# A change to a kernel

A Trainium2 kernel in raw Bass. Each change is traced through the code before it is run; then its result is given, and at the end why.

## The inputs

From the reference program:

~~~python
D_MODEL = 1024
BATCH = 1
SEQ = 1024
DEPTH = 1
CHUNK = 64
D_MIX = D_MODEL
RWKV_HEADS = 8
RWKV_HEAD_DIM = 64
RWKV_WIDTH = RWKV_HEADS * RWKV_HEAD_DIM
DECAY_RANK = 64
A_RANK = 64
GATE_RANK = 128
GN_EPS = 64e-5
ATTN_HEADS = 8
ATTN_HEAD_DIM = 64
ATTN_WIDTH = ATTN_HEADS * ATTN_HEAD_DIM
IDX_HEADS = 8
IDX_DIM = 64
MAX_TOPK = 256
Q_BLOCK = 64
REL_BUCKETS = 32
REL_MAX_DISTANCE = 128
D_FF = 4 * D_MODEL
PLE_DIM = 256
NORM_EPS = 1e-6
LN_EPS = 1e-6
NEG_INF = -1e30
RWKV_SPLITS = (RWKV_WIDTH, DECAY_RANK, RWKV_WIDTH, RWKV_WIDTH, A_RANK, GATE_RANK)
RWKV_COLS = sum(RWKV_SPLITS)
DSA_SPLITS = (ATTN_WIDTH, ATTN_WIDTH, ATTN_WIDTH, IDX_HEADS * IDX_DIM, IDX_DIM, IDX_HEADS)
DSA_COLS = sum(DSA_SPLITS)
IN_COLS = RWKV_COLS + DSA_COLS
kernel_name = 'hybrid_rwkv7_dsa_stream_block'
_drawn_inputs = setup_inputs
def setup_inputs(seed: int = 0) -> dict:
    key = jax.random.key(seed)
    ks = iter(jax.random.split(key, 32))
    nrm = lambda shape, s: jax.random.normal(next(ks), shape, jnp.float32) * s
    gain = lambda shape: 1.0 + nrm(shape, 0.05)
    H, N = RWKV_HEADS, RWKV_HEAD_DIM
    return {
        'x': nrm((BATCH, SEQ, D_MODEL), 1.0),
        'p': nrm((DEPTH, BATCH, SEQ, PLE_DIM), 1.0),
        'w_in': nrm((DEPTH, D_MODEL, IN_COLS), D_MODEL ** -0.5),
        'shift_mu': jax.random.uniform(next(ks), (DEPTH, RWKV_COLS), jnp.float32),
        'rwkv_w0': nrm((DEPTH, RWKV_WIDTH), 1.0) - 1.0,
        'rwkv_w2': nrm((DEPTH, DECAY_RANK, RWKV_WIDTH), 0.5 * DECAY_RANK ** -0.5),
        'rwkv_a0': nrm((DEPTH, RWKV_WIDTH), 0.1),
        'rwkv_a2': nrm((DEPTH, A_RANK, RWKV_WIDTH), 0.5 * A_RANK ** -0.5),
        'rwkv_g2': nrm((DEPTH, GATE_RANK, RWKV_WIDTH), GATE_RANK ** -0.5),
        'rwkv_k_k': 0.85 + nrm((DEPTH, RWKV_WIDTH), 0.05),
        'rwkv_k_a': 1.0 + nrm((DEPTH, RWKV_WIDTH), 0.05),
        'rwkv_r_k': nrm((DEPTH, H, N), 0.1),
        'rwkv_ln_g': gain((DEPTH, RWKV_WIDTH)),
        'rwkv_ln_b': nrm((DEPTH, RWKV_WIDTH), 0.02),
        'idx_k_ln_g': gain((DEPTH, IDX_DIM)),
        'idx_k_ln_b': nrm((DEPTH, IDX_DIM), 0.02),
        'rel_bias': nrm((REL_BUCKETS, ATTN_HEADS), 0.5),
        'w_out': nrm((DEPTH, D_MIX, D_MODEL), D_MIX ** -0.5),
        'w_ffn1': nrm((DEPTH, D_MODEL, D_FF), D_MODEL ** -0.5),
        'w_ffn2': nrm((DEPTH, D_FF, D_MODEL), D_FF ** -0.5),
        'w_ple': nrm((DEPTH, PLE_DIM, D_MODEL), PLE_DIM ** -0.5),
        'w_ple_gate': nrm((DEPTH, D_MODEL, D_MODEL), D_MODEL ** -0.5),
        'norm_mix_pre': gain((DEPTH, D_MODEL)),
        'norm_mix_post': gain((DEPTH, D_MODEL)),
        'norm_ffn_pre': gain((DEPTH, D_MODEL)),
        'norm_ffn_post': gain((DEPTH, D_MODEL)),
        'norm_ple_pre': gain((DEPTH, D_MODEL)),
        'norm_ple_post': gain((DEPTH, D_MODEL)),
    }
def setup_inputs(seed=0):
    import zlib
    import numpy as np
    out = dict(_drawn_inputs(seed))
    spreads = {}
    factors = {'rwkv_k_k': 19.687,
     'rwkv_ln_b': 4.167,
     'idx_k_ln_g': 2.935,
     'idx_k_ln_b': 19.26,
     'norm_ple_pre': 5.697}
    for name, (base, spread) in spreads.items():
        noise = np.random.default_rng([zlib.crc32(name.encode()), seed]).standard_normal(out[name].shape)
        drawn = base * np.exp(spread * noise) if base else spread * noise
        out[name] = __import__('jax').numpy.asarray(drawn.astype(out[name].dtype))
    for name, factor in factors.items():
        out[name] = (out[name] * factor).astype(out[name].dtype)
    return out
~~~

## The kernel

This version passes the check below. Parts that the changes do not touch are left out, as marked.

~~~python
from contextlib import ExitStack
import numpy as np
import concourse.bass as bass
from concourse import mybir
from concourse.alu_op_type import AluOpType as ALU
F32 = mybir.dt.float32
F32R = mybir.dt.float32r
U32 = mybir.dt.uint32
I32 = mybir.dt.int32
ACT = mybir.ActivationFunctionType
AX = mybir.AxisListType
P = 128
SEQ = 1024
D = 1024
KB = D // P
HALF = 512
NH = SEQ // HALF
# ... lines 18 to 21 left out
HEADS = 8
PAIRS = HEADS // 2
N = 64
# ... lines 25 to 34 left out
MIX_PRE, MIX_POST, FFN_PRE, FFN_POST, PLE_PRE, PLE_POST = range(6)
MU_R, MU_K, MU_V, W0, A0, K_K, K_A, R_K = range(8)
LEVELS = (1, 2, 4, 8, 16, 32)
CI = 0
# ... lines 39 to 50 left out
class Scope(ExitStack):
    made = 0
    def __init__(self, nc):
        super().__init__()
        self.nc = nc
        Scope.made += 1
        self.tag = Scope.made
        self.numbers = []
    def sb(self, name, shape, dtype):
        return self.enter_context(self.nc.sbuf_tensor(f"{name}_{self.tag}", shape, dtype))
    def pb(self, name, shape, dtype):
        return self.enter_context(self.nc.psum_tensor(f"{name}_{self.tag}", shape, dtype))
    def sem(self, name):
        if not self.numbers:
            self.callback(self.clear)
        got = self.enter_context(self.nc.semaphore(f"{name}_{self.tag}"))
        self.numbers.append(got.num)
        return got
# ... lines 69 to 75 left out
class Link:
    def __init__(self, eng, sem):
        self.eng, self.sem, self.done, self.base, self.n = eng, sem, 0, 0, 0
    def __call__(self, ins):
        self.n += 1
        ins.then_inc(self.sem, 1)
        self.eng.wait_ge(self.sem, self.base + self.n)
# ... lines 83 to 85 left out
    def leave(self, per, steps):
        assert self.n == per, (self.n, per)
        self.done += per * steps
        self.base, self.n = self.done, 0
def shape_constants():
    t = np.arange(P)
    same = (t[:, None] // CHUNK) == (t[None, :] // CHUNK)
    ident = np.eye(P)
# ... lines 94 to 102 left out
    table = np.concatenate([ident, ones2, strict, incl, strict, incl, low[0], *[x.T for x in low], swap, hind], 1)
# ... lines 104 to 106 left out
    for c in range(BVEC):
        rel = REL0 + c
        n = abs(rel)
        large = 8 + sum(n >= x for x in (12, 16, 23, 32, 46, 64, 91))
        onehot[(16 if rel > 0 else 0) + (n if n < 8 else large), c] = 1.0
    return table.astype(np.float32), causal.astype(np.float32), onehot.astype(np.float32)
def block_steps(eng, count):
    if count > 1:
        with eng.Fori(0, count // 2) as i:
            for u in range(2):
# ... lines 117 to 180 stand in the diff
        self.hi = [ctx.sb(f"{name}_hi{u}", [P, KB * P], F32R) for u in range(2)]
        self.lo = [ctx.sb(f"{name}_lo{u}", [P, KB * P], F32R) for u in range(2)]
        self.loaded = [ctx.sem(f"{name}_loaded{u}") for u in range(2)]
        self.rounded = ctx.sem(f"{name}_rounded")
        self.split = ctx.sem(f"{name}_split")
        self.multiplied = ctx.sem(f"{name}_multiplied")
    def credit_split(self, pool):
        pool.sem_inc(self.split, 2)
    def credit_multiplied(self, pe):
        pe.sem_inc(self.multiplied, 2)
    def load(self, sp, tile, j, u):
        sp.wait_ge(self.split, j + 1)
        sp.dma_start(self.raw[:, u, :], tile).then_inc(self.loaded[u], 16)
    def round(self, act, j, i, u):
        act.wait_ge(self.loaded[u], i * 16 + 16)
        act.wait_ge(self.multiplied, j + 1)
        act.activation(self.hi[u][:, :], self.raw[:, u, :], ACT.Copy).then_inc(self.rounded, 1)
# ... lines 198 to 203 stand in the diff
        for k in range(kblocks):
            col = slice(k * width + m * P, k * width + (m + 1) * P)
            pe.matmul(acc[:, cut], w.hi[u][:, col], hi[:, k, cut], start=(k == 0), stop=False)
            pe.matmul(acc[:, cut], w.hi[u][:, col], lo[:, k, cut], start=False, stop=False)
            last = pe.matmul(acc[:, cut], w.lo[u][:, col], hi[:, k, cut], start=False, stop=(k == kblocks - 1))
    return last
class Projection:
    def __init__(self, nc, ctx, io, zT, hi, lo, first, own_place=True):
        self.w = Weights(nc, ctx, "w_in")
        self.io, self.zT, self.h, self.first = io, zT, (hi, lo), first
        self.z = ctx.sb("z_out", [P, 2, SEQ], F32) if own_place else None
        self.acc = ctx.pb("z_acc", [P, 2, SEQ], F32)
        self.copied = ctx.sem("z_copied")
        self.stored = [ctx.sem(f"z_block_stored{u}") for u in range(2)]
    def start_loads(self, sp):
        for u in range(2):
            sp.sem_inc(self.stored[u], 16)
            self.w.load(sp, self.io["w_in"][self.first + u], u, u)
    def store(self, sp, j, u, more=True):
        if more:
            self.w.load(sp, self.io["w_in"][j + (self.first + 2)], j + 2, u)
# ... lines 225 to 229 left out
    def multiply(self, pe, j, u):
        pe.wait_ge(self.w.split, j + 3)
        pe.wait_ge(self.copied, j + 1)
        dense(pe, self.acc[:, u, :], self.w, u, *self.h, KB, P, 0).then_inc(self.w.multiplied, 1)
    def credit_copied(self, act):
        act.sem_inc(self.copied, 2)
    def copy(self, act, j, i, u):
        act.wait_ge(self.w.multiplied, j + 3)
        act.wait_ge(self.stored[u], i * 16 + 16)
        act.activation(self.z[:, u, :], self.acc[:, u, :], ACT.Copy).then_inc(self.copied, 1)
def load_x(nc, io, x):
    with Scope(nc) as ctx:
        loaded = ctx.sem("x_loaded")
        block = ctx.enter_context(nc.Block())
        @block.sync
        def _(sp):
            sp.dma_start(x[:, :, :], io["xT"]).then_inc(loaded, 16)
            sp.wait_ge(loaded, 16)
def ffn(nc, io, hi, lo, total):
    CB4 = 4
    CHUNKS = DFF // P // CB4
    UNITS = 2 * CB4
    with Scope(nc) as ctx:
        w = Weights(nc, ctx, "w_ffn")
        fh = ctx.sb("ffn_hi", [P, CB4, SEQ], F32R)
        fl = ctx.sb("ffn_lo", [P, CB4, SEQ], F32R)
        relu = ctx.sb("ffn_relu", [P, SEQ], F32)
        sq = ctx.sb("ffn_square", [P, SEQ], F32)
        acc = ctx.pb("ffn_acc", [P, 2, 2, SEQ], F32)
        read = ctx.sem("ffn_acc_read")
        chunk = ctx.sem("ffn_chunk_ready")
        own = ctx.sem("ffn_vector_own")
        cleared = ctx.sem("ffn_cleared")
        block = ctx.enter_context(nc.Block())
        @block.sync
        def _(sp):
            with sp.Fori(0, CHUNKS * UNITS // 2) as i:
                for u in range(2):
                    w.load(sp, io["w_ffn"][i * 2 + u], i * 2 + u, u)
        @block.scalar
        def _(act):
            with act.Fori(0, CHUNKS * UNITS // 2) as i:
                for u in range(2):
                    w.round(act, i * 2 + u, i, u)
        @block.gpsimd
        def _(pool):
            w.credit_split(pool)
            with pool.Fori(0, CHUNKS * UNITS // 2) as i:
                for u in range(2):
                    w.remainder(pool, i * 2 + u, u)
        @block.tensor
        def _(pe):
            w.credit_multiplied(pe)
            with pe.Fori(0, CHUNKS) as c:
                for n in range(UNITS):
                    j, u = c * UNITS + n, n % 2
                    pe.wait_ge(w.split, j + 3)
                    pe.wait_ge(read, j + 1)
# ... lines 288 to 297 stand in the diff
            link(dve.memset(total[:, :, :], 0.0))
            dve.sem_inc(read, 2)
            with dve.Fori(0, CHUNKS) as c:
                link.enter(c, 2 * CB4)
                for n in range(UNITS):
                    j, u = c * UNITS + n, n % 2
                    dve.wait_ge(w.multiplied, j + 3)
                    if n < CB4:
                        dve.tensor_scalar(relu[:, :], acc[:, u, 0, :], 0.0, None, ALU.max).then_inc(read, 1)
                        dve.wait_ge(read, j + 3)
                        link(dve.tensor_tensor(sq[:, :], relu[:, :], relu[:, :], ALU.mult))
                        link(dve.tensor_copy(fh[:, n, :], sq[:, :]))
                        dve.tensor_tensor(fl[:, n, :], sq[:, :], fh[:, n, :].bitcast(F32), ALU.subtract).then_inc(chunk, 1)
                        dve.wait_ge(chunk, c * CB4 + n + 1)
                    else:
                        m = 2 * (n - CB4)
                        dve.tensor_tensor(total[:, m:m + 2, :], total[:, m:m + 2, :], acc[:, u, :, :], ALU.add).then_inc(read, 1)
                        dve.wait_ge(read, j + 3)
                link.leave(2 * CB4, CHUNKS)
def dense_to(nc, src, hi, lo, out):
    with Scope(nc) as ctx:
        w = Weights(nc, ctx, "w_square")
        acc = ctx.pb("square_acc", [P, 2, SEQ], F32)
        copied = ctx.sem("square_copied")
        block = ctx.enter_context(nc.Block())
        @block.sync
        def _(sp):
            for j, i, u in block_steps(sp, KB):
                w.load(sp, src[j], j, u)
        @block.scalar
        def _(act):
            for j, i, u in block_steps(act, KB):
                w.round(act, j, i, u)
        @block.gpsimd
        def _(pool):
            w.credit_split(pool)
            for j, i, u in block_steps(pool, KB):
                w.remainder(pool, j, u)
        @block.tensor
        def _(pe):
            w.credit_multiplied(pe)
            for j, i, u in block_steps(pe, KB):
                pe.wait_ge(w.split, j + 3)
                pe.wait_ge(copied, j + 1)
                dense(pe, acc[:, u, :], w, u, hi, lo, KB, P, 0).then_inc(w.multiplied, 1)
        @block.vector
        def _(dve):
            dve.sem_inc(copied, 2)
            for j, i, u in block_steps(dve, KB):
                dve.wait_ge(w.multiplied, j + 3)
                dve.tensor_copy(out[:, j, :], acc[:, u, :]).then_inc(copied, 1)
def split_rows(nc, sources, hi, lo):
    blocks = len(sources)
    with Scope(nc) as ctx:
        raw = ctx.sb("rows_raw", [P, blocks, SEQ], F32)
        loaded = [ctx.sem(f"rows_loaded{k}") for k in range(blocks)]
        rounded = ctx.sem("rows_rounded")
        block = ctx.enter_context(nc.Block())
        @block.sync
        def _(sp):
            for k, src in enumerate(sources):
                to = raw[:, k, :]
                if len(src.shape) == 3:
                    to = to.rearrange("f (i t) -> f i t", i=TILES)
                sp.dma_start(to, src).then_inc(loaded[k], 16)
        @block.scalar
        def _(act):
            for k in range(blocks):
                act.wait_ge(loaded[k], 16)
                act.activation(hi[:, k, :], raw[:, k, :], ACT.Copy).then_inc(rounded, 1)
        @block.vector
        def _(dve):
            for k in range(blocks):
                dve.wait_ge(rounded, k + 1)
                dve.tensor_tensor(lo[:, k, :], raw[:, k, :], hi[:, k, :].bitcast(F32), ALU.subtract)
def per_layer(nc, io, hi, lo, out):
    PB = PLE // P
    with Scope(nc) as outer:
# ... lines 376 to 381 left out
        with Scope(nc) as ctx:
            w = Weights(nc, ctx, "w_gate")
            gate = ctx.sb("gate", [P, 2, SEQ], F32)
            acc = ctx.pb("gate_acc", [P, 2, 2, SEQ], F32)
# ... lines 386 to 389 left out
            def _(sp):
                for j in range(KB):
                    w.load(sp, io["w_gate"][j], j, j % 2)
            @block.scalar
            def _(act):
                w.round(act, 0, 0, 0)
                for j in range(KB):
                    if j + 1 < KB:
                        w.round(act, j + 1, (j + 1) // 2, (j + 1) % 2)
                    act.wait_ge(w.multiplied, j + 3)
                    if j >= 2:
                        act.wait_ge(read, j - 1)
                    act.activation(gate[:, j % 2, :], acc[:, j % 2, 0, :], ACT.Sigmoid).then_inc(gated, 1)
            @block.gpsimd
            def _(pool):
                w.credit_split(pool)
                for j in range(KB):
                    w.remainder(pool, j, j % 2)
            @block.tensor
            def _(pe):
                w.credit_multiplied(pe)
                for j in range(KB):
# ... lines 412 to 415 left out
                    col = slice(j * P, (j + 1) * P)
                    for h in range(NH):
                        cut = slice(h * HALF, (h + 1) * HALF)
# ... lines 419 to 422 left out
                    dense(pe, acc[:, u, 0, :], w, u, hi, lo, KB, P, 0).then_inc(w.multiplied, 1)
            @block.vector
            def _(dve):
                for j in range(KB):
                    dve.wait_ge(gated, j + 1)
                    dve.tensor_tensor(out[:, j, :], gate[:, j % 2, :], acc[:, j % 2, 1, :], ALU.mult).then_inc(read, 1)
A_T, R_T, B_T, K_T, V_T, BONUS, GATE = range(7)
def project_and_prepare(nc, io, zT, hi, lo, out, rw, ends):
    HEAD = PAIR_BLK + 3
    COUNT = KI_BLK + 1
    with Scope(nc) as ctx:
# ... lines 434 to 441 left out
        csum, before = ctx.sb("rate_sum", [P, SEQ], F32), ctx.sb("rate_sum_before", [P, SEQ], F32)
        e_c = ctx.sb("exp_c", [P, SEQ], F32)
        e_neg, e_before = rate, before
        kk, sq = ctx.sb("kk", [P, SEQ], F32), ctx.sb("kk_squared", [P, SEQ], F32)
        root, inv, mix = sq, sq, diff
# ... lines 447 to 455 left out
        own, low_rank, gates, summed, exped, squares, normed, rooted, shifted, done, stored, vmixed, copied = [
# ... lines 457 to 461 left out
        block = ctx.enter_context(nc.Block())
        def steps(eng):
# ... lines 464 to 468 left out
        def _(sp):
            proj.start_loads(sp)
            for dst, src in ((mu_wg, io["mu_wg"]), (same_head, io["table"][:, CB:CB + P])):
                sp.dma_start(dst[:, :], src).then_inc(ldw, 16)
# ... lines 473 to 491 left out
        def _(act):
            def copy(j, b, u):
                act.wait_ge(w.multiplied, j + 3)
                act.activation(z[b][:, 1:SEQ + 1], proj.acc[:, u, :], ACT.Copy).then_inc(proj.copied, 1)
            proj.credit_copied(act)
            w.round(act, 0, 0, 0)
            for j in range(HEAD):
# ... lines 499 to 502 left out
                if j == PAIR_BLK + 1:
                    act.wait_ge(mixed_wg, 2)
                    act.activation(wa[0:N, :], out[0:N, 0, :], ACT.Tanh).then_inc(acted_wg, 1)
                    act.activation(wa[N:P, :], out[N:P, 0, :], ACT.Copy).then_inc(acted_wg, 1)
                    act.activation(sg[:, :], out[:, 1, :], ACT.Sigmoid).then_inc(acted_wg, 1)
            for p, blocks, _, _ in steps(act):
# ... lines 509 to 513 left out
                act.activation(rate[:, :], ps_w[:, :], ACT.Sigmoid, bias=par[:, W0:W0 + 1]).then_inc(gates, 1)
                act.activation(a[:, :], ps_a[:, :], ACT.Sigmoid, bias=par[:, A0:A0 + 1]).then_inc(gates, 1)
                act.wait_ge(kk_ready, p + 1)
                act.activation(sq[:, :], kk[:, :], ACT.Square).then_inc(squares, 1)
                w.round(act, *blocks[2])
                act.wait_ge(summed, p * 2 + 1)
                copy_next(0)
                act.wait_ge(normed, p + 1)
                act.activation(root[:, :], ps_k[:, :], ACT.Sqrt).then_inc(rooted, 1)
                act.wait_ge(summed, p * 2 + 2)
                act.wait_ge(ends_stored, p * 16 + 16)
                act.activation(e_c[:, :], csum[:, :], ACT.Exp, scale=-KAPPA).then_inc(exped, 1)
                act.activation(e_neg[:, :], csum[:, :], ACT.Exp, scale=KAPPA).then_inc(exped, 1)
                act.activation(e_before[:, :], before[:, :], ACT.Exp, scale=-KAPPA).then_inc(exped, 1)
                act.wait_ge(low_rank, p * 3 + 3)
                act.wait_ge(stored, p * 112 + 112)
                act.activation(out[:, GATE, :], ps_g[:, :], ACT.Copy).then_inc(copied, 1)
# ... lines 531 to 544 left out
        def _(pe):
# ... lines 546 to 550 left out
            def both(ps, lhs, rhs):
                for h in range(NH):
                    cut = slice(h * HALF, (h + 1) * HALF)
# ... lines 554 to 643 left out
def rwkv_chunks(nc, io, rw, ends, y):
    G = 2
    QS = PAIRS // G
# ... lines 647 to 649 left out
    with Scope(nc) as ctx:
        tab = ctx.sb("shape_table", [P, CW], F32)
        ident = tab[:, CI:CI + P]
# ... lines 653 to 670 left out
        diag = per_group("chunk_diagonal", [P, 4, 2, P + N])
# ... lines 672 to 696 left out
        loaded = [[ctx.sem(f"factors_loaded{g}{u}") for u in range(2)] for g in range(G)]
        stored = [[ctx.sem(f"y_stored{g}{u}") for u in range(2)] for g in range(G)]
        block = ctx.enter_context(nc.Block())
# ... lines 700 to 717 left out
        def _(sp):
            def load(g, n, u):
# ... lines 720 to 855 left out
        def _(act):
            for q, lg, lu, g, tail, front in turns(act):
# ... lines 858 to 873 left out
                if front:
# ... lines 875 to 877 left out
                    for c in range(2):
                        rows = slice(c * N, (c + 1) * N)
                        src = b[0][rows, :].rearrange("p (x e k) -> p x e k", x=4, e=2)
# ... lines 881 to 913 left out
        def _(dve):
# ... lines 915 to 924 left out
            for q, lg, lu, g, tail, front in turns(dve):
# ... lines 926 to 930 left out
                def add(l):
                    if lg is None:
                        return
                    dve.wait_ge(s[lg]["level_sum"], lu[0] * LV + l + 1)
                    x = slice(0, 2) if l < LV - 1 else slice(1, 2)
                    dve.tensor_tensor(tt[lg][:, :, x, :], tt[lg][:, :, x, :], bank[lg][1][:, :].rearrange("p (e x t) -> p e x t", e=2, x=2)[:, :, x, :], ALU.add).then_inc(s[lg]["level_added"], 1)
# ... lines 937 to 1001 left out
def index_prepare(nc, io, zT, kiT, wi, near):
    with Scope(nc) as ctx:
        sk = nc.dram_tensor("bias_skewed", (HEADS, P * (BVEC + 1)), F32, kind="Internal").ap()
        ident = ctx.sb("identity", [P, P], F32)
        onehot = ctx.sb("bucket_onehot", [32, BVEC], F32)
        table = ctx.sb("bias_table", [32, HEADS, P], F32)
# ... lines 1008 to 1017 left out
        loaded, own, biased, bias_out, skewed, nearly, kt_done, kt_copied, rooted, twice_done, ki_done = [
            ctx.sem(n) for n in ("loaded", "own", "biased", "bias_out", "skewed", "near_loaded", "key_transposed",
                                 "key_copied", "rooted", "twice_done", "key_back")]
        block = ctx.enter_context(nc.Block())
        @block.sync
        def _(sp):
            for dst, src in ((ident, io["table"][:, CI:CI + P]), (onehot, io["onehot"]), (zki, zT[KI_BLK]), (idx_ln, io["idx_ln"])):
                sp.dma_start(dst[:, :], src).then_inc(loaded, 16)
            sp.dma_start(table[:, :, :], io["bias"]).then_inc(loaded, 16)
            sp.wait_ge(bias_out, HEADS)
            for h in range(HEADS):
                sp.dma_start(sk[h].rearrange("(r c) -> r c", c=BVEC + 1)[:, 0:BVEC], vec[:, h, :]).then_inc(skewed, 16)
            sp.wait_ge(skewed, 16 * HEADS)
            for h in range(HEADS):
                sp.dma_start(near[:, h, :], sk[h, P - 1:P - 1 + P * BVEC].rearrange("(r c) -> r c", c=BVEC)[:, 0:BWIN]).then_inc(nearly, 16)
            sp.wait_ge(nearly, 16 * HEADS)
# ... lines 1034 to 1048 left out
        def _(act):
            act.wait_ge(kt_copied, 2)
            act.activation(sd[:, :], mv[:, :, 1], ACT.Sqrt, bias=ln_eps[:, 0:1]).then_inc(rooted, 1)
# ... lines 1052 to 1076 left out
def values_by_time(nc, io, zT, va):
    with Scope(nc) as ctx:
        ident = ctx.sb("identity", [P, P], F32)
        zv = ctx.sb("z_values", [P, PAIRS, SEQ], F32)
        ps_v = ctx.pb("ps_values", [P, PAIRS, SEQ], F32)
        loaded = ctx.sem("loaded")
        v_done, v_copied = ctx.sem("v_done"), ctx.sem("v_copied")
        block = ctx.enter_context(nc.Block())
        @block.sync
        def _(sp):
            sp.dma_start(ident[:, :], io["table"][:, CI:CI + P]).then_inc(loaded, 16)
            sp.dma_start(zv[:, :, :], zT[AV_BLK:AV_BLK + PAIRS].rearrange("b f s -> f b s")).then_inc(loaded, 16)
        @block.tensor
        def _(pe):
            pe.wait_ge(loaded, 32)
            for p in range(PAIRS):
                for t in range(TILES):
                    last = pe.transpose(ps_v[:, p, t * P:(t + 1) * P], zv[:, p, t * P:(t + 1) * P], ident[:, :])
                last.then_inc(v_done, 1)
        @block.scalar
        def _(act):
            for p in range(0, PAIRS, 2):
                act.wait_ge(v_done, p + 1)
                act.activation(va[:, :, p, :], ps_v[:, p, :].rearrange("s (t f) -> s t f", t=TILES), ACT.Copy).then_inc(v_copied, 1)
        @block.vector
        def _(dve):
            for p in range(1, PAIRS, 2):
                dve.wait_ge(v_done, p + 1)
                dve.tensor_copy(va[:, :, p, :], ps_v[:, p, :].rearrange("s (t f) -> s t f", t=TILES)).then_inc(v_copied, 1)
def index_scores(nc, io, zT, kiT, wi, score, causal):
    tiles = list(range(FIRST, TILES))
    with Scope(nc) as ctx:
# ... lines 1109 to 1111 left out
        loaded = [ctx.sem(f"qi_loaded{u}") for u in range(2)]
        cl, multiplied, relued, summed, own = [ctx.sem(n) for n in ("causal_loaded", "multiplied", "relued", "summed", "own")]
        block = ctx.enter_context(nc.Block())
        @block.sync
        def _(sp):
            sp.dma_start(causal[:, :], io["causal"]).then_inc(cl, 16)
            for j, t in enumerate(tiles):
                if j >= 2:
                    sp.wait_ge(multiplied, (j - 1) * HEADS)
                sp.dma_start(qi[:, j % 2, :, :], zT[QI_BLK:QI_BLK + PAIRS, :, t * P:(t + 1) * P].rearrange("b f q -> f b q")).then_inc(loaded[j % 2], 16)
        @block.tensor
        def _(pe):
            for j, t in enumerate(tiles):
                keys = (t + 1) * P
                pe.wait_ge(loaded[j % 2], 16 * (j // 2 + 1))
                for h in range(HEADS):
# ... lines 1128 to 1130 left out
                    for c in range(0, keys, HALF):
                        cut = slice(c, min(c + HALF, keys))
# ... lines 1133 to 1135 left out
        def _(act):
            for j, t in enumerate(tiles):
                keys = (t + 1) * P
                for h in range(HEADS):
                    n = j * HEADS + h
                    act.wait_ge(multiplied, n + 1)
                    if n >= 2:
                        act.wait_ge(summed, n - 1)
                    act.activation(rl[:, n % 2, 0:keys], ps[:, n % 2, 0:keys], ACT.Relu, scale=IDX ** -0.5).then_inc(relued, 1)
# ... lines 1145 to 1161 left out
def project_and_select(nc, io, zT, hi, lo, score, mask, causal):
    tiles = list(range(FIRST, TILES))
    T = len(tiles)
    COUNT = ZBLKS - AV_BLK
    with Scope(nc) as ctx:
# ... lines 1167 to 1172 left out
        above, equal, rank, ones = [ctx.sb(n, [P, SEQ], F32) for n in ("above", "equal", "rank", "ones_row")]
        STEPS, BITS = COUNT // 2 - 1, 6
# ... lines 1175 to 1180 left out
        block = ctx.enter_context(nc.Block())
        @block.sync
        def _(sp):
            proj.start_loads(sp)
            for j, i, u in block_steps(sp, COUNT - 2):
                proj.store(sp, j, u)
            for j in (COUNT - 2, COUNT - 1):
                proj.store(sp, j, j % 2, more=False)
            proj.wait_stored(sp, COUNT - 1)
        @block.scalar
        def _(act):
            def counts(n):
                act.wait_ge(asked, n + 1)
                for t in shared:
                    j = t - FIRST
                    act.activation(signs[t][:, :], score[t][:, :], ACT.Sign, bias=minus[:, j:j + 1], accum_out=count[:, j:j + 1]).then_inc(counted, 1)
# ... lines 1197 to 1210 left out
        def _(pool):
            w.credit_split(pool)
            for j, i, u in block_steps(pool, COUNT):
                w.remainder(pool, j, u)
        @block.tensor
        def _(pe):
            w.credit_multiplied(pe)
            for j, i, u in block_steps(pe, COUNT):
                proj.multiply(pe, j, u)
# ... lines 1220 to 1278 left out
def attend(nc, io, zT, y, mask, va, near):
    UNITS = 2 * TILES
    with Scope(nc) as ctx:
        ident = ctx.sb("identity", [P, P], F32)
# ... lines 1283 to 1291 left out
        tot, inv = [ctx.sb(n, [P, 2, 2], F32) for n in ("row_sum", "inverse_sum")]
# ... lines 1293 to 1297 left out
        loaded, stored = [[ctx.sem(f"{n}{u}") for u in range(2)] for n in ("kq_loaded", "y_stored")]
# ... lines 1299 to 1302 left out
        block = ctx.enter_context(nc.Block())
# ... lines 1304 to 1308 left out
        def _(sp):
            sp.dma_start(ident[:, :], io["table"][:, CI:CI + P]).then_inc(il, 16)
            for u in range(2):
                sp.dma_start(qT[u][:, :], zT[Q_BLK + u]).then_inc(loaded[u], 16)
                sp.dma_start(kT[u][:, :], zT[AK_BLK + u]).then_inc(loaded[u], 16)
            for u in range(2):
                sp.wait_ge(done, TILES * (u + 3))
                sp.dma_start(y[u], yo[u][:, :]).then_inc(stored[u], 16)
                sp.dma_start(qT[u][:, :], zT[Q_BLK + 2 + u]).then_inc(loaded[u], 16)
                sp.dma_start(kT[u][:, :], zT[AK_BLK + 2 + u]).then_inc(loaded[u], 16)
# ... lines 1319 to 1324 left out
        def _(pool):
            for i, u, before, tiles in pairs(pool):
                for t in range(TILES):
                    keys, w = (t + 1) * P, min((t + 1) * P, BWIN)
                    for e in range(2):
                        pool.wait_ge(maxed, before + (2 * t + e + 1))
                        pool.sem_inc(wait_passed[1], 1)
                        pool.tensor_tensor(mh[e][:, BWIN - w:BWIN], mask[t][:, keys - w:keys], near[:, i * 4 + (2 * u + e), BWIN - w:BWIN], ALU.add).then_inc(biased, 1)
        @block.tensor
        def _(pe):
            pe.wait_ge(il, 16)
            for i, u, before, tiles in pairs(pe):
                def logits(n):
# ... lines 1338 to 1340 left out
                    for c in range(0, keys, HALF):
                        cut = slice(c, min(c + HALF, keys))
                        last = pe.matmul(ps_s[e][:, cut], qs[u][f, t * P:(t + 1) * P], kT[u][f, cut], start=True, stop=True)
                    last.then_inc(scored, 1)
                def turn_o(t):
                    pe.wait_ge(o_ready, tiles + (t + 1))
                    pe.transpose(ps_o[t % 2][:, P:2 * P], o[:, t % 2, :], ident[:, :]).then_inc(o_turned, 1)
                pe.wait_ge(scaled, i * 2 + (u + 1))
# ... lines 1349 to 1370 left out
        def _(act):
            for i, u, before, tiles in pairs(act):
                def exponentials(n):
                    t, e = n // 2, n % 2
                    act.wait_ge(negated, before + (n + 1))
                    act.activation(pr[e][:, 0:(t + 1) * P], lg[e][:, 0:(t + 1) * P], ACT.Exp, bias=neg[:, e:e + 1], accum_out=tot[:, t % 2, e:e + 1]).then_inc(exped, 1)
                act.wait_ge(loaded[u], i * 32 + 32)
                act.activation(qs[u][:, :], qT[u][:, :], ACT.Copy, scale=N ** -0.5).then_inc(scaled, 1)
                exponentials(0)
                exponentials(1)
                for n in range(UNITS):
# ... lines 1382 to 1384 left out
                    act.activation(ptr[e][:, 0:(t + 1) * P], ps_p[:, 0:(t + 1) * P], ACT.Copy).then_inc(turned_copied, 1)
# ... lines 1386 to 1388 left out
        def _(dve):
# ... lines 1390 to 1400 left out
            with dve.Fori(0, PAIRS // 2) as i:
                link.enter(i, 2 * PER)
                for u in range(2):
                    before, tiles = i * (2 * UNITS) + u * UNITS, i * (2 * TILES) + u * TILES
                    def row_max(n):
# ... lines 1406 to 1412 left out
                        if keys > w:
                            dve.tensor_tensor_reduce(lg[e][:, 0:keys - w], ps_s[e][:, 0:keys - w], mask[t][:, 0:keys - w], 1.0, 2 * NEG,
                                                     ALU.add, ALU.max, top_far[:, e:e + 1])
                        dve.tensor_tensor_reduce(lg[e][:, keys - w:keys], ps_s[e][:, keys - w:keys], mh[e][:, BWIN - w:BWIN], 1.0, 2 * NEG,
                                                 ALU.add, ALU.max, top_near[:, e:e + 1]).then_inc(maxed, 1)
# ... lines 1418 to 1429 left out
                    for n in range(UNITS):
# ... lines 1431 to 1435 left out
                        if e == 1:
                            dve.wait_ge(exped, before + (n + 3))
                            link(dve.reciprocal(inv[:, t % 2, :], tot[:, t % 2, :]))
                            dve.wait_ge(weighted, before + (n + 3))
                            for h in range(2):
                                last = dve.tensor_scalar(o[:, t % 2, h * N:(h + 1) * N], ps_o[t % 2][:, h * N:(h + 1) * N], inv[:, t % 2, h:h + 1], None, ALU.mult)
# ... lines 1442 to 1446 left out
        stored = ctx.sem("x_stored")
        block = ctx.enter_context(nc.Block())
        @block.sync
        def _(sp):
            sp.dma_start(out, x[:, :, :]).then_inc(stored, 16)
            sp.wait_ge(stored, 16)
# ... lines 1453 to 1470 stand in the diff
            ends = nc.dram_tensor("chunk_decays", (PAIRS, SEQ // CHUNK, P), F32, kind="Internal").ap()
            with Scope(nc) as c2:
                held = c2.sb("factors_then_masks", [P, 7 * SEQ], F32)
                near = held[:, 0:HEADS * BWIN].rearrange("p (h c) -> p h c", h=HEADS)
                first = [HEADS * BWIN + t * (t + 1) // 2 * P for t in range(TILES + 1)]
                mask = [held[:, first[t]:first[t + 1]] for t in range(TILES)]
                with Scope(nc) as c3:
                    hi = c3.sb("h_hi", [P, KB, SEQ], F32R)
# ... lines 1479 to 1486 stand in the diff
                    causal = c3.sb("causal", [P, BWIN], F32)
                    score = [None] * FIRST + [c3.sb(f"score{t}", [P, (t + 1) * P], F32) for t in range(FIRST, TILES)]
                    index_prepare(nc, io, zT, kiT, wi, near)
                    index_scores(nc, io, zT, kiT, wi, score, causal)
                    project_and_select(nc, io, zT, hi, lo, score, mask, causal)
                va = c2.sb("values_by_time", [P, TILES, PAIRS, P], F32)
# ... lines 1493 to 1496 left out
        with Scope(nc) as c2:
            x = c2.sb("x", [P, KB, SEQ], F32)
            hi = c2.sb("h_hi", [P, KB, SEQ], F32R)
            lo = c2.sb("h_lo", [P, KB, SEQ], F32R)
            y = c2.sb("y", [P, KB, SEQ], F32)
            load_x(nc, io, x)
            if "w" in parts:
# ... lines 1504 to 1518 stand in the diff
    w_in = a["w_in"][0]
    cuts = np.cumsum([0, 512, 64, 512, 512, 64, 128, 512, 512, 512, 512, 64, 8])
    r, zw, k, v, za, zg, q, ak, av, qi, ki, wi = [np.arange(x, y) for x, y in zip(cuts[:-1], cuts[1:])]
    cols = np.concatenate([zw, za, zg] + [x[p * P:(p + 1) * P] for p in range(PAIRS) for x in (r, k, v)] + [qi, ki, wi])
    pad = np.zeros((D, AV_BLK * P - len(cols)), w_in.dtype)
# ... lines 1524 to 1528 left out
    table, causal, onehot = shape_constants()
# ... lines 1530 to 1534 left out
    gains = np.stack([a[n][0].reshape(KB, P) for n in
                      ("norm_mix_pre", "norm_mix_post", "norm_ffn_pre", "norm_ffn_post", "norm_ple_pre", "norm_ple_post")])
    out = {
        "xT": a["x"][0].T.reshape(KB, P, SEQ).transpose(1, 0, 2),
# ... lines 1539 to 1542 left out
        "w_ple": a["w_ple"][0].reshape(2, P, D).transpose(1, 0, 2),
        "w_ffn": np.concatenate([w1.reshape(8, 4, P, KB * P), w2], 1).reshape(64, P, KB * P),
        "gains": gains.transpose(2, 0, 1),
# ... lines 1546 to 1551 left out
        "bias": np.broadcast_to(a["rel_bias"][:, :, None], (32, HEADS, P)),
        "table": table,
# ... lines 1554 to 1557 left out
def kernel(**inputs):
# ... lines 1559 to 1562 left out
    io = {n: nc.dram_tensor(n, v.shape, mybir.dt.from_np(v.dtype), kind="ExternalInput").ap() for n, v in arrays.items()}
    io["out"] = nc.dram_tensor("out", (P, KB, SEQ), F32, kind="ExternalOutput").ap()
    zT = nc.dram_tensor("zT", (ZBLKS, P, SEQ), F32, kind="Internal").ap()
# ... lines 1566 to 1571 left out
~~~

## The check

Each version is built for the chip and then run in the instruction-level simulator with its race detector on. The run must end, and the outputs must be finite and agree with the reference within bounds. A version can fail by a data race, a semaphore race, a deadlock, NaN or inf, wrong values, a read of memory that it has not written, or a refusal by the build. The simulator fills memory that was never written with NaN and refuses most reads of bytes that still belong to an earlier tile.

## Change 1, to the kernel above

~~~diff
--- before.py
+++ after.py
@@ -117,64 +117,147 @@
                 yield i * 2 + u, i, u
     if count % 2:
         yield count - 1, count // 2, 0
-def norm_block(nc, src, gain, eps_t, ones, hi=None, lo=None, add_to=None):
+class Norm:
+    QS = HALF // P
+    def __init__(self, nc, ctx, name, src, gain, common, out, out_free):
+        self.src, self.gain, self.out, self.out_free = src, gain, out, out_free
+        self.eps, self.ones, self.mean, self.ident = common
+        self.sq = ctx.sb(f"{name}_squares", [P, 4, HALF], F32)
+        self.root = ctx.sb(f"{name}_root", [P, NH, self.QS], F32)
+        self.inv = ctx.sb(f"{name}_inverse", [P, NH, self.QS], F32)
+        self.diag = ctx.sb(f"{name}_diagonal", [P, NH, self.QS, P], F32)
+        self.ps_mean = ctx.pb(f"{name}_means", [P, NH, HALF], F32)
+        self.ps_inv = ctx.pb(f"{name}_spread", [P, NH, HALF], F32)
+        self.squared, self.summed, self.rooted, self.inverted, self.diagonal, self.spread, self.scaled = [
+            ctx.sem(f"{name}_{n}") for n in ("squared", "summed", "rooted", "inverted", "diagonal", "spread", "scaled")]
+    def square(self, act, n):
+        h, k = n // KB, n % KB
+        if n >= 4:
+            act.wait_ge(self.summed, n - 3)
+        act.activation(self.sq[:, n % 4, :], self.src[:, k, h * HALF:(h + 1) * HALF], ACT.Square).then_inc(self.squared, 1)
+    def sum(self, pe, n):
+        h, k = n // KB, n % KB
+        pe.wait_ge(self.squared, n + 1)
+        for t in range(self.QS):
+            last = pe.matmul(self.ps_mean[:, h, t:t + 1], self.sq[:, n % 4, t * P:(t + 1) * P], self.mean[:, 0:1],
+                             start=(k == 0 and t == 0), stop=(k == KB - 1 and t == self.QS - 1))
+        last.then_inc(self.summed, 1)
+    def take_root(self, act, h):
+        act.wait_ge(self.summed, (h + 1) * KB)
+        act.activation(self.root[:, h, :], self.ps_mean[:, h, 0:self.QS], ACT.Sqrt, bias=self.eps[:, 0:1]).then_inc(self.rooted, 1)
+    def invert(self, dve, h):
+        dve.wait_ge(self.rooted, h + 1)
+        dve.reciprocal(self.inv[:, h, :], self.root[:, h, :]).then_inc(self.inverted, 1)
+        dve.wait_ge(self.inverted, h + 1)
+        for t in range(self.QS):
+            last = dve.tensor_scalar(self.diag[:, h, t, :], self.ident[:, :], self.inv[:, h, t:t + 1], None, ALU.mult)
+        last.then_inc(self.diagonal, 1)
+    def spread_inverse(self, pe, h):
+        pe.wait_ge(self.diagonal, h + 1)
+        pe.matmul(self.ps_inv[:, h, :], self.ones[:, :], self.diag[:, h, :, :], start=True, stop=True).then_inc(self.spread, 1)
+    def scale(self, dve, n):
+        h, k = n // KB, n % KB
+        if k == 0:
+            dve.wait_ge(self.spread, h + 1)
+        self.out_free(dve, n)
+        dve.scalar_tensor_tensor(self.out[:, n % 4, :], self.src[:, k, h * HALF:(h + 1) * HALF], self.gain[:, k:k + 1],
+                                 self.ps_inv[:, h, :], ALU.mult, ALU.mult).then_inc(self.scaled, 1)
+def norms(nc, common, x, y=None, post=None, pre=None, hi=None, lo=None, load=None):
+    STEPS = NH * KB
+    blocks = [(n, n % KB, slice(n // KB * HALF, (n // KB + 1) * HALF)) for n in range(STEPS)]
     with Scope(nc) as ctx:
-        sq = ctx.sb("norm_sq", [P, 4, HALF], F32)
-        root = ctx.sb("norm_root", [P, NH, HALF], F32)
-        inv = ctx.sb("norm_inv", [P, NH, HALF], F32)
-        out = ctx.sb("norm_out", [P, 4, HALF], F32)
-        sums = ctx.pb("norm_sums", [P, NH, HALF], F32)
-        squared = ctx.sem("norm_squared")
-        summed = ctx.sem("norm_summed")
-        rooted = ctx.sem("norm_rooted")
-        inverted = ctx.sem("norm_inverted")
-        scaled = ctx.sem("norm_scaled")
-        rounded = ctx.sem("norm_rounded")
-        written = ctx.sem("norm_written")
+        ready = [ctx.sem(f"x_ready{v}") for v in range(2)]
+        written = [ctx.sem(f"lo_written{v}") for v in range(2)]
+        rounded = ctx.sem("hi_rounded")
+        loaded = [ctx.sem(f"x_loaded{k}") for k in range(KB)] if load is not None else None
+        def by_both(sems):
+            def free(eng, n):
+                if n >= 4:
+                    eng.wait_ge(sems[n % 2], (n - 4) // 2 + 1)
+            return free
+        if y is not None:
+            out_y = ctx.sb("normed_y", [P, 4, HALF], F32)
+            ny = Norm(nc, ctx, "post", y, post, common, out_y, by_both(ready))
+        if pre is not None:
+            out_x = ctx.sb("normed_x", [P, 4, HALF], F32)
+            nx = Norm(nc, ctx, "pre", x, pre, common, out_x, by_both(written))
         block = ctx.enter_context(nc.Block())
-        steps = [(h, k) for h in range(NH) for k in range(KB)]
+        @block.sync
+        def _(sp):
+            if load is not None:
+                for k in range(KB):
+                    sp.dma_start(x[:, k, :], load[:, k, :]).then_inc(loaded[k], 16)
+                for k in range(KB):
+                    sp.wait_ge(loaded[k], 16)
         @block.scalar
         def _(act):
-            for h in range(NH):
-                for k in range(KB):
-                    n = h * KB + k
-                    if n >= 4:
-                        act.wait_ge(summed, n - 3)
-                    act.activation(sq[:, n % 4, :], src[:, k, h * HALF:(h + 1) * HALF], ACT.Square).then_inc(squared, 1)
-            for h in range(NH):
-                act.wait_ge(summed, (h + 1) * KB)
-                act.activation(root[:, h, :], sums[:, h, :], ACT.Sqrt, scale=1.0 / D, bias=eps_t[:, 0:1]).then_inc(rooted, 1)
-            if hi is not None:
-                for n, (h, k) in enumerate(steps):
-                    act.wait_ge(scaled, n + 1)
-                    act.activation(hi[:, k, h * HALF:(h + 1) * HALF], out[:, n % 4, :], ACT.Copy).then_inc(rounded, 1)
+            if y is not None:
+                for n in range(STEPS):
+                    ny.square(act, n)
+                    if n == KB:
+                        ny.take_root(act, 0)
+                ny.take_root(act, 1)
+            if pre is not None:
+                for n in range(STEPS + KB):
+                    if n < STEPS:
+                        if y is not None:
+                            act.wait_ge(ready[n % 2], n // 2 + 1)
+                        elif load is not None and n < KB:
+                            act.wait_ge(loaded[n], 16)
+                        nx.square(act, n)
+                        if n == KB:
+                            nx.take_root(act, 0)
+                    if n == STEPS:
+                        nx.take_root(act, 1)
+                    if n >= KB:
+                        m, k, cut = blocks[n - KB]
+                        act.wait_ge(nx.scaled, m + 1)
+                        act.activation(hi[:, k, cut], out_x[:, m % 4, :], ACT.Copy).then_inc(rounded, 1)
         @block.tensor
         def _(pe):
-            for n, (h, k) in enumerate(steps):
-                pe.wait_ge(squared, n + 1)
-                pe.matmul(sums[:, h, :], ones[:, :], sq[:, n % 4, :], start=(k == 0), stop=(k == KB - 1)).then_inc(summed, 1)
+            for norm in ([ny] if y is not None else []) + ([nx] if pre is not None else []):
+                for n in range(STEPS):
+                    norm.sum(pe, n)
+                    if n == KB:
+                        norm.spread_inverse(pe, 0)
+                norm.spread_inverse(pe, 1)
         @block.vector
         def _(dve):
-            for h in range(NH):
-                dve.wait_ge(rooted, h + 1)
-                dve.reciprocal(inv[:, h, :], root[:, h, :]).then_inc(inverted, 1)
-                dve.wait_ge(inverted, h + 1)
-                for k in range(KB):
-                    n = h * KB + k
-                    if n >= 4:
-                        dve.wait_ge(written, n - 3)
-                    dve.scalar_tensor_tensor(out[:, n % 4, :], src[:, k, h * HALF:(h + 1) * HALF], gain[:, k:k + 1],
-                                             inv[:, h, :], ALU.mult, ALU.mult).then_inc(scaled, 1)
+            def add(n):
+                m, k, cut = blocks[n]
+                dve.wait_ge(ny.scaled, m + 1)
+                dve.tensor_tensor(x[:, k, cut], x[:, k, cut], out_y[:, m % 4, :], ALU.add).then_inc(ready[0], 1)
+            def remainder(n):
+                m, k, cut = blocks[n]
+                dve.wait_ge(rounded, m + 1)
+                dve.tensor_tensor(lo[:, k, cut], out_x[:, m % 4, :], hi[:, k, cut].bitcast(F32), ALU.subtract).then_inc(written[0], 1)
+            if y is not None:
+                for n in range(STEPS):
+                    if n % KB == 0:
+                        ny.invert(dve, n // KB)
+                    ny.scale(dve, n)
+                    if n % 2:
+                        add(n - 1)
+            if pre is not None:
+                for n in range(STEPS):
+                    if n % KB == 0:
+                        nx.invert(dve, n // KB)
+                    nx.scale(dve, n)
+                    if n >= 2 and n % 2 == 0:
+                        remainder(n - 2)
+                remainder(STEPS - 2)
         @block.gpsimd
         def _(pool):
-            for n, (h, k) in enumerate(steps):
-                cut = slice(h * HALF, (h + 1) * HALF)
-                if hi is not None:
-                    pool.wait_ge(rounded, n + 1)
-                    pool.tensor_tensor(lo[:, k, cut], out[:, n % 4, :], hi[:, k, cut].bitcast(F32), ALU.subtract).then_inc(written, 1)
-                else:
-                    pool.wait_ge(scaled, n + 1)
-                    pool.tensor_tensor(add_to[:, k, cut], add_to[:, k, cut], out[:, n % 4, :], ALU.add).then_inc(written, 1)
+            if y is not None:
+                for n in range(1, STEPS, 2):
+                    m, k, cut = blocks[n]
+                    pool.wait_ge(ny.scaled, m + 1)
+                    pool.tensor_tensor(x[:, k, cut], x[:, k, cut], out_y[:, m % 4, :], ALU.add).then_inc(ready[1], 1)
+            if pre is not None:
+                for n in range(1, STEPS, 2):
+                    m, k, cut = blocks[n]
+                    pool.wait_ge(rounded, m + 1)
+                    pool.tensor_tensor(lo[:, k, cut], out_x[:, m % 4, :], hi[:, k, cut].bitcast(F32), ALU.subtract).then_inc(written[1], 1)
 class Weights:
     def __init__(self, nc, ctx, name):
         self.raw = ctx.sb(f"{name}_raw", [P, 2, KB * P], F32)
@@ -198,6 +281,14 @@
     def remainder(self, pool, j, u):
         pool.wait_ge(self.rounded, j + 1)
         pool.tensor_tensor(self.lo[u][:, :], self.raw[:, u, :], self.hi[u][:, :].bitcast(F32), ALU.subtract).then_inc(self.split, 1)
+def dense_block(pe, acc, w, u, hi, lo, k, kblocks, width, m):
+    col = slice(k * width + m * P, k * width + (m + 1) * P)
+    for h in range(NH):
+        cut = slice(h * HALF, (h + 1) * HALF)
+        pe.matmul(acc[:, cut], w.hi[u][:, col], hi[:, k, cut], start=(k == 0), stop=False)
+        pe.matmul(acc[:, cut], w.hi[u][:, col], lo[:, k, cut], start=False, stop=False)
+        last = pe.matmul(acc[:, cut], w.lo[u][:, col], hi[:, k, cut], start=False, stop=(k == kblocks - 1))
+    return last
 def dense(pe, acc, w, u, hi, lo, kblocks, width, m):
     for h in range(NH):
         cut = slice(h * HALF, (h + 1) * HALF)
@@ -288,10 +379,12 @@
                     if n < CB4:
                         dense(pe, acc[:, u, 0, :], w, u, hi, lo, KB, P, 0).then_inc(w.multiplied, 1)
                     else:
-                        if n == CB4:
-                            pe.wait_ge(chunk, c * CB4 + CB4)
-                        dense(pe, acc[:, u, 0, :], w, u, fh, fl, CB4, 2 * P, 0)
-                        dense(pe, acc[:, u, 1, :], w, u, fh, fl, CB4, 2 * P, 1).then_inc(w.multiplied, 1)
+                        for k in range(CB4):
+                            if n == CB4 and k in (0, CB4 - 1):
+                                pe.wait_ge(chunk, c * CB4 + (k + 1 if k else CB4 - 1))
+                            for m in range(2):
+                                last = dense_block(pe, acc[:, u, m, :], w, u, fh, fl, k, CB4, 2 * P, m)
+                        last.then_inc(w.multiplied, 1)
         @block.vector
         def _(dve):
             link = Link(dve, own)
@@ -1453,18 +1546,23 @@
 def build(nc, io, zT, y_rwkv, y_attn, parts="zradwfp"):
     with Scope(nc) as ctx:
         ones = ctx.sb("ones", [P, P], F32)
+        mean = ctx.sb("mean_column", [P, 1], F32)
+        ident = ctx.sb("norm_identity", [P, P], F32)
         gains = ctx.sb("gain_cols", [P, 6, KB], F32)
         eps_t = ctx.sb("eps", [P, 1], F32)
+        common = (eps_t, ones, mean, ident)
         with Scope(nc) as c2:
             loaded = c2.sem("gains_loaded")
             block = c2.enter_context(nc.Block())
             @block.sync
             def _(sp):
                 sp.dma_start(gains[:, :, :], io["gains"]).then_inc(loaded, 16)
-                sp.wait_ge(loaded, 16)
+                sp.dma_start(ident[:, :], io["table"][:, CI:CI + P]).then_inc(loaded, 16)
+                sp.wait_ge(loaded, 32)
             @block.vector
             def _(dve):
                 dve.memset(ones[:, :], 1.0)
+                dve.memset(mean[:, :], 1.0 / D)
                 dve.memset(eps_t[:, :], NORM_EPS)
         if "z" in parts:
             rw = nc.dram_tensor("rwkv_factors", (PAIRS, TILES, P, 7, P), F32, kind="Internal").ap()
@@ -1479,8 +1577,7 @@
                     lo = c3.sb("h_lo", [P, KB, SEQ], F32R)
                     with Scope(nc) as c4:
                         x = c4.sb("x_in", [P, KB, SEQ], F32)
-                        load_x(nc, io, x)
-                        norm_block(nc, x, gains[:, MIX_PRE, :], eps_t, ones, hi=hi, lo=lo)
+                        norms(nc, common, x, pre=gains[:, MIX_PRE, :], hi=hi, lo=lo, load=io["xT"])
                     project_and_prepare(nc, io, zT, hi, lo, held[:, :].rearrange("p (q s) -> p q s", q=7), rw, ends)
                     kiT = c3.sb("index_keys", [P, SEQ], F32)
                     wi = c3.sb("index_weights", [P, TILES, HEADS], F32)
@@ -1504,15 +1601,13 @@
                 rows = [y_rwkv[p * TILES:(p + 1) * TILES].rearrange("i f t -> f i t") for p in range(PAIRS)]
                 split_rows(nc, rows + [y_attn[p] for p in range(PAIRS)], hi, lo)
                 dense_to(nc, io["w_out"], hi, lo, y)
-                norm_block(nc, y, gains[:, MIX_POST, :], eps_t, ones, add_to=x)
             if "f" in parts:
-                norm_block(nc, x, gains[:, FFN_PRE, :], eps_t, ones, hi=hi, lo=lo)
+                norms(nc, common, x, y if "w" in parts else None, gains[:, MIX_POST, :], gains[:, FFN_PRE, :], hi, lo)
                 ffn(nc, io, hi, lo, y)
-                norm_block(nc, y, gains[:, FFN_POST, :], eps_t, ones, add_to=x)
             if "p" in parts:
-                norm_block(nc, x, gains[:, PLE_PRE, :], eps_t, ones, hi=hi, lo=lo)
+                norms(nc, common, x, y if "f" in parts else None, gains[:, FFN_POST, :], gains[:, PLE_PRE, :], hi, lo)
                 per_layer(nc, io, hi, lo, y)
-                norm_block(nc, y, gains[:, PLE_POST, :], eps_t, ones, add_to=x)
+                norms(nc, common, x, y, gains[:, PLE_POST, :])
             store_x(nc, x, io["out"])
 def lay_out(inputs):
     a = {k: np.asarray(v) for k, v in inputs.items()}
~~~

### Trace

1. Hunks in order.
 - `norm_block` becomes class `Norm` plus `norms`. Per Norm: `sq` [P,4,512], `root` and `inv` [P,2,4], `diag` [P,2,4,128], PSUM `ps_mean` and `ps_inv` [P,2,512], seven semaphores. Shared: `ready[2]`, `written[2]`, `rounded`, `loaded[8]`, `out_y`, `out_x`.
 - `dense_block` is added: one k for both halves.
 - `ffn` second product: k outer, m inner, `chunk` waited at two values.
 - `build`: new `mean`, `ident`, `common`; a second DMA, wait 32.
 - First norm loads x itself; later norms are fused in pairs.

2. Space. One Norm takes 2 + 2 banks of PSUM, two take 8, exactly the 16 KiB. Nothing printed in `build` holds PSUM around them. In SBUF each Norm is 8 KiB + 4 KiB + 64 B, so two plus `out_y` and `out_x` are about 40 KiB. Beside x, hi, lo, y (128 KiB) and about 1.3 KiB of constants that is near 170 KiB, below 208. `ffn`: 128 + 24 (weights) + 32 + 8 + 1.3 = about 193 KiB. The persistent growth is about 0.5 KiB; totals of the selection and attention phases cannot be formed, since lines are left out.

3. Constants. `mean` is memset to 1/1024 and `ident` loaded before the first `norms`. Two DMAs share `loaded`, but only the full 32 is waited. `common = (eps_t, ones, mean, ident)` matches `self.eps, self.ones, self.mean, self.ident`.

4. Does `sum` accumulate rightly? For h=0, k=0, t=0 start is true, and the Trainium skill's PSUM page says this clears bits over the bank and written quadrants; M=128 covers all four. t=1..3 write columns 1..3 without start, find bits clear and overwrite. At k=1, t=0 the bit is set, so it adds. No other start hits that bank: h=1 is the next bank. Output is [128 tokens, 1] = sq.T @ (1/D), so the eight blocks add to the mean square. `Sqrt` with bias eps and no scale is then right. Only columns 0:4 are read, all written.

5. `spread_inverse`: lhsT is ones [128,128], rhs `diag[:, h, :, :]` is [128, 4, 128], output 512 fp32, one bank. Row m, column t·128+j gets the sum over p of ident[p,j]·inv[p,t] = inv of token j in tile t. This matches the transposed layout. Zeros times finite values give no NaN. The rhs has three dims against two of the output; element counts agree at 512, and whether the builder compares more is not shown.

6. Operands. `scale` on the vector engine takes x from SBUF, a [P,1] gain and one PSUM tensor, so the single-PSUM-input limit holds. GpSimd touches only x, `out_*`, hi, lo, never PSUM.

7. Are bank accesses ordered? `take_root(0)` reads bank 0 of `ps_mean` after summed >= 8, while `sum(8)` writes bank 1. `scale` 0..7 reads `ps_inv` bank 0 after spread >= 1; the PE's next write there is bank 1. ny and nx have separate tensors. No shared bank.

8. Slots of `sq`: `square(4)` waits summed >= 1, the last of the four matmuls of block 0; `square(15)` waits 12, block 11. The skill states that matmuls finish in program order, so an increment on `last` covers the four.

9. Does the inverse have its read-after-write cover? `reciprocal` increments `inverted`, waited at h+1 before the four `tensor_scalar`. `rooted` orders the input. `diagonal` on the fourth; the vector queue is strict FIFO. Each h has its own slice, with no reuse.

10. y phase. DVE: scale 0, scale 1, add 0, scale 2, scale 3, add 2, scale 4. `scale(4)` waits ready[0] >= 1: add 0 is already issued. `scale(5)` waits ready[1] >= 1: GpSimd block 1, which needs ny.scaled >= 2. `scale(15)` waits ready[1] >= 6: block 11 is the sixth odd one. `scale(14)` waits ready[0] >= 6: block 10, added after scale 11. Last add is 14, after scale 15. Each semaphore has one incrementing engine, so no mixed increments.

11. Hand-over to x. The scalar engine waits ready[n%2] >= n//2+1 before `nx.square(n)`: n=0 gives add 0, n=7 gives ready[1] >= 4 (block 7), n=15 gives ready[1] >= 8. Is `nx.scale`'s read of x ordered behind GpSimd's write? It waits nx.spread >= 1, which follows diagonal, rooted, summed >= 8, squares 0..7 and hence their ready waits. For h=1, spread >= 2 covers 8..15.

12. Deadlock in the x phase. Scalar, n=8: square 8 (summed >= 5), root 0 (summed >= 8), then waits scaled >= 1. PE: sum 8 needs squared 9, already issued; then diagonal >= 1 from DVE after root 0; spread; DVE scales 0. Scalar copies m=0, rounded 1. DVE scale 1, scale 2, remainder 0 (rounded >= 1). Scale 4 waits written[0] >= 1, satisfied. Scale 5 waits written[1] >= 1: GpSimd block 1 on rounded >= 2, scalar at n=9. Square 13 waits summed >= 10, and PE has passed the spread by then. Scale 7 needs block 3, rounded 4, scalar n=11.

13. Crossing halves: scalar n=15 copies m=7 on scaled >= 8, supplied by scale 7. DVE at n=8 waits rooted >= 2. Scalar n=16 takes root 1 (summed >= 16) before copying m=8. PE spreads 1, DVE scales 8, then remainder 6. Scale 10 waits written[0] >= 4: remainder 6. Ends with remainder 12 at n=14 and remainder 14 after the loop. No cycle.

14. Slot of `out_x`: scale n waits written for n-4, and written follows rounded, so the scalar read is also finished.

15. Loads: `load[:, k, :]` of `xT` (P, KB, SEQ) fits `x[:, k, :]`. Scalar waits loaded[n] for n < 8; blocks 8..15 reread the same k. Each load has its own semaphore, and sync waits each before the block ends. DVE's read follows all eight through step 11's chain. With `pre` None, only ny code runs and `hi` is unused.

16. `ffn`. At n=4, k=0 waits chunk >= 4c+3, covering fh/fl 0..2; k=3 waits 4c+4. That fourth unit needs multiplied from n=3, already queued. Start at k=0 opens each of four separate banks (m, h); no second start hits them. Columns k·256+m·128 end at 1024. Next chunk's DVE write to fh 0 waits multiplied of j=8(c+1), after all reads of chunk c.

17. Dropped calls: MIX_POST with FFN_PRE, FFN_POST with PLE_PRE, PLE_POST alone. Order of additions to x and the sources stay as before; y is reset by `ffn` only after its norm finishes.

18. Forecast: no fault found. The riskiest new access is the vector engine's read of x in `nx.scale` after GpSimd's add; `act.wait_ge(ready[n % 2], n // 2 + 1)` closes it. What remains is the builder's view of the three-dim moving operand and unseen space totals. A pass is expected.

Verdict before the run: it passes the check (chance of passing: 86 in 100).

### Result

The version passed the check.

## Why change 1 passed

A near version deadlocked:

~~~text
DeadlockException: Deadlock detected!
simulate(): machine quiescent with 72 timeline(s) still parked — deadlock:
  core 0 I-120: parked on SemWait { wait: SyncWait { sync_type: semaphore, id: 120, ant_name: Some("pre_scaled_6"), wait_mode: sem_ge_imm, wait_value: Some(1), wait_reg: None }, receive_overhead_ns: 8 }
  core 0 I-215: parked on SemWait { wait: SyncWait { sync_type: semaphore, id: 114, ant_name: Some("pre_squared_6"), wait_mode: sem_ge_imm, wait_value: Some(10), wait_reg: None }, receive_overhead_ns: 29 }
[cut]
~~~

From that version to this one:

~~~diff
--- before.py
+++ after.py
@@ -195,6 +195,7 @@
                 for n in range(STEPS):
                     ny.square(act, n)
-                for h in range(NH):
-                    ny.take_root(act, h)
+                    if n == KB:
+                        ny.take_root(act, 0)
+                ny.take_root(act, 1)
             if pre is not None:
                 for n in range(STEPS + KB):
@@ -205,5 +206,5 @@
                             act.wait_ge(loaded[n], 16)
                         nx.square(act, n)
-                        if n % KB == KB - 1 and n < KB:
+                        if n == KB:
                             nx.take_root(act, 0)
                     if n == STEPS:
@@ -218,5 +219,5 @@
                 for n in range(STEPS):
                     norm.sum(pe, n)
-                    if n == KB + 1:
+                    if n == KB:
                         norm.spread_inverse(pe, 0)
                 norm.spread_inverse(pe, 1)
~~~

The tightest place is the x phase of `norms`, where the scalar engine both squares blocks and copies scaled ones. At n = 8 it issues `nx.square(act, 8)`, then `take_root(act, 0)`, and parks on `act.wait_ge(nx.scaled, m + 1)` with value 1. At that point `squared` stands at 9. The tensor engine runs `norm.sum(pe, 8)`, which waits for 9, and then `if n == KB:` lets `spread_inverse(pe, 0)` go. That feeds `spread`, the first `scale`, and `scaled` = 1, so the scalar engine moves on.

The near version had `if n == KB + 1:` there. Its tensor engine had to pass `sum(pe, 9)` first, which waits for `squared` >= 10. The tenth square comes only after the scalar engine's wait for `scaled` >= 1. The message prints both sides: `pre_scaled_6` wanting 1 and `pre_squared_6` wanting 10. The cycle comes from the code's own counts, and the message agrees with it. The moved `nx.take_root(act, 0)` is not what breaks it: either place comes before the scalar wait. In the y phase the scalar engine has no wait on `scaled`, so the late spread alone would not close a cycle there (not run alone). The moved `ny.take_root(act, 0)` does matter: by the code's counts, with both roots after all sixteen squares, the tensor engine would stop in `spread_inverse(pe, 0)` with `summed` at 10, while `square(act, 14)` waits for 11. The run stopped before that, in the first `norms` call, which has no y.

On a chip. No chip run of this version is shown, and a pass in the simulator leaves that open.

The trace in hindsight. The forecast was right. Step 12 decided it: square 8 is issued before the scalar wait, sum 8 needs only nine squares, and the spread follows at once. Steps 10, 11 and 13 carry the other hand-overs, and their counts hold when recounted: `scale(14)` waits for `ready[0]` >= 6, and `scale(10)` for `written[0]` >= 4. The result settles, for build and simulator, step 5's doubt about the three-dim moving operand and step 2's totals for phases with left-out lines. Step 18 named the read of x as the riskiest access, while the near version shows the spread's place was the thinnest margin; step 12 had closed that too.

To carry over. When software-pipelining one engine's loop so that it waits on a result it helps feed, count how many inputs it has issued before that wait, and check that the engine producing the result needs no more than that many first.
